# A change to a kernel

A Trainium2 kernel in raw Bass. Each change is traced through the code before it is run; then its result is given, and at the end why.

## The inputs

From the reference program:

~~~python
D_MODEL = 1024
BATCH = 1
SEQ = 256
DEPTH = 1
POOL_GROUPS = 4
POOL_WINDOWS = (2, 4, 8, 16)
POOL_GROUP_W = 128
POOL_W = POOL_GROUPS * POOL_GROUP_W
POOL_OUT_GROUP_W = D_MODEL // POOL_GROUPS
ATTN_HEADS = 16
HEAD_DIM = 64
ATTN_W = ATTN_HEADS * HEAD_DIM
Q_BLOCK = 128
N_BRANCH = 2
IN_W = POOL_W + 3 * ATTN_W + ATTN_HEADS + N_BRANCH * D_MODEL
PEER_HEADS = 8
N_KEYS = 128
N_EXPERTS = N_KEYS * N_KEYS
PEER_HALF = 128
PEER_KEY_DIM = 2 * PEER_HALF
PEER_TOPK = 16
TOK_CHUNK = 128
N_MOD = 6
EPS = 1e-6
NEG_INF = -1e30
DEPTH_2 = 2
N_A_LAYERS = DEPTH_2 // 2
N_B_LAYERS = DEPTH_2 - N_A_LAYERS
D_FF = 2816
RWKV_HEAD = 64
RWKV_HEADS = D_MODEL // RWKV_HEAD
LORA_DECAY = 64
LORA_AAA = 64
LORA_GATE = 160
RWKV_LN_EPS = 64e-5
N_SHIFT_MIX = 6
DIFF_HEAD = 64
DIFF_HEADS = D_MODEL // (2 * DIFF_HEAD)
DIFF_V_HEAD = 2 * DIFF_HEAD
NORM_EPS = 1e-6
SUBLN_EPS = 1e-5
_drawn_inputs = setup_inputs
def setup_inputs(seed=0):
    out = dict(first_inputs(seed))
    for name, value in second_inputs(seed + 1).items():
        if name != "x":
            out[name + "_2"] = value
    return out
def setup_inputs(seed=0):
    import zlib
    import numpy as np
    out = dict(_drawn_inputs(seed))
    spreads = {}
    factors = {'norm1_g': 3.675,
     'pool_scale': 4.824,
     'norm2_g': 8.656,
     'ffn_norm_2': 3.25,
     'mix_norm_2': 4.357,
     'rwkv_w1_2': 7.176,
     'rwkv_w2_2': 6.918,
     'rwkv_a0_2': 4.648,
     'rwkv_k_k_2': 64.0,
     'rwkv_k_a_2': 8.0,
     'rwkv_ln_g_2': 64.0,
     'rwkv_ln_b_2': 64.0,
     'kv_norm_2': 44.414,
     'k_norm_2': 52.389,
     'diff_q_norm_2': 64.0,
     'diff_subln_2': 64.0,
     'diff_lambda_2': 3.587}
    for name, (base, spread) in spreads.items():
        noise = np.random.default_rng([zlib.crc32(name.encode()), seed]).standard_normal(out[name].shape)
        drawn = base * np.exp(spread * noise) if base else spread * noise
        out[name] = __import__('jax').numpy.asarray(drawn.astype(out[name].dtype))
    for name, factor in factors.items():
        out[name] = (out[name] * factor).astype(out[name].dtype)
    return out
~~~

## The kernel

This version passes the check below. Parts that the changes do not touch are left out, as marked.

~~~python
import math
from contextlib import ExitStack
import concourse.bass as bass
from concourse import mybir
F32 = mybir.dt.float32
F32R = mybir.dt.float32r
U32 = mybir.dt.uint32
I32 = mybir.dt.int32
ALU = mybir.AluOpType
ACT = mybir.ActivationFunctionType
AXX = mybir.AxisListType.X
P = 128
# ... lines 13 to 15 left out
TT = T // P
WRING = 3
SLOTW = 2048
CW = SLOTW // KT
EPS = 1e-6
NEG = -1e30
HEADS, DH = 16, 64
# ... lines 23 to 30 left out
DIFF_HEADS = 8
RROWS = 12
# ... lines 33 to 35 left out
BASE, NSLOTS = {}, 0
# ... lines 37 to 50 left out
        self.engine, self.done, self.count = engine, done, 0
# ... lines 52 to 57 left out
def build_program(nc, A, out):
    ctx = ExitStack()
    with ctx:
# ... lines 61 to 63 left out
        def S(name):
            if name not in sems:
                sems[name] = ctx.enter_context(nc.semaphore(name))
            return sems[name]
# ... lines 68 to 72 left out
        hh = sb("hh", [P, KT, T], F32R)
        hl = sb("hl", [P, KT, T], F32R)
# ... lines 75 to 79 left out
        ones = sb("ones", [P, T])
# ... lines 81 to 84 left out
        half_ones = sb("half_ones", [P, 2])
# ... lines 86 to 88 left out
        stat = sb("stat", [P, 24])
        w_f = sb("w_f", [P, KT, HEADS])
        bank_pair = [ctx.enter_context(nc.psum_tensor(f"bank_pair{i}", [P, 1024], F32)) for i in range(4)]
        bank = [bank_pair[i // 2][:, i % 2 * 512:(i % 2 + 1) * 512] for i in range(8)]
# ... lines 93 to 248 left out
            def upto(self, n):
                while self.next <= min(n, NSLOTS - 1):
                    m = self.next
                    split_hi(self.act, m, m % WRING, slot_landed(m))
                    self.next += 1
# ... lines 254 to 256 left out
            def upto(self, n):
                while self.next <= min(n, NSLOTS - 1):
                    split_lo(self.dve, self.next, self.next % WRING)
                    self.next += 1
# ... lines 261 to 268 left out
        def fresh_norm(pe, n):
            if n in DEFERRED:
                return fresh(pe, "gain_hi", KT * DEFERRED.index(n), 1, f"norm{n}")
            return fresh(pe, "norm_hh", 4 * n, 2, f"norm{n}")
        def fresh_products(pe, b, wh, wl, hi, lo, mode, ready, late_low=None):
# ... lines 274 to 296 left out
        def project(pe, n, hi, lo, mode, ready=None):
            number = projection_number(n)
            b = bank[number % 2]
            wh, wl = slot_view(w_hi[n % WRING]), slot_view(w_lo[n % WRING])
            if n == 0:
                pe.wait_ge(S("w_hi"), 1)
            else:
                pe.wait_ge(S("w_lo"), n + 1)
            if number >= 2:
                pe.wait_ge(S(f"proj_free{number % 2}"), number // 2)
            if ready:
                fresh_products(pe, b, wh, wl, hi, lo, mode, ready, 0 if n == 0 else None).then_inc(S("slot_done"), 1)
                return
            for part in range(2):
                for k in range(KT):
                    for m, (wp, ap) in enumerate(((wh, hi), (wh, lo), (wl, hi))):
                        if mode == "F":
                            lhs, rhs = wp[:, k, part * P:(part + 1) * P], ap[:, k, :]
                        else:
                            lhs, rhs = ap[:, k, part * P:(part + 1) * P], wp[:, k, :]
                        mm = pe.matmul(b[:, part * CW:(part + 1) * CW], lhs, rhs, start=(k == 0 and m == 0),
                                       stop=(k == KT - 1 and m == 2))
            mm.then_inc(S("slot_done"), 1)
# ... lines 320 to 339 left out
        def norm_act(act, n, hi):
            if n > 0:
                norm_squares(act, n)
            for kp in range(4):
                act.wait_ge(S("norm_hf"), 4 * n + kp + 1)
                act.activation(hh[:, 2 * kp:2 * kp + 2, :], hf[:, 2 * kp:2 * kp + 2, :], ACT.Copy).then_inc(S("norm_hh"), 1)
        def norm_pool(pool, n):
# ... lines 347 to 355 left out
            pool.tensor_scalar(stat[:, 2:4].unsqueeze(2), ss, 1.0 / D, EPS, ALU.mult, ALU.add).then_inc(S("norm_ms"), 1)
            pool.wait_ge(S("norm_ms"), n + 1)
            pool.tensor_tensor(stat[:, 4:6], stat[:, 2:4], stat[:, 6:8], ALU.pow).then_inc(S("norm_rstd"), 1)
# ... lines 359 to 425 left out
        def gain_hi(act, n, hh_free):
            def gain(kp):
                xf_piece(act, n, kp)
                for k in (2 * kp, 2 * kp + 1):
                    act.activation(hh[:, k, :], xf[:, k, :], ACT.Copy, scale=col(GAIN[n], k)).then_inc(S("gain_hi"), 1)
# ... lines 431 to 451 left out
        def square_sum_pe(pe, n):
            pe.wait_ge(S("square_sum"), TOTALS[n])
            pe.matmul(bank[3][:, 0:T], ones[:, 0:P], square_total[:, 0:T], start=True, stop=True).then_inc(S("mean_square"), 1)
        def load_root(act):
            act.activation(root_probe, eps_column, ACT.Sqrt)
        def rms_root(act, n):
            act.wait_ge(S("mean_square"), ROOTS.index(n) + 1)
            act.activation(rms_row, bank[3][:, 0:T], ACT.Sqrt, scale=1.0 / D, bias=eps_column).then_inc(S("rms_root"), 1)
        def rms_inverse(dve, n):
            dve.wait_ge(S("rms_root"), ROOTS.index(n) + 1)
            dve.reciprocal(rms_row, rms_row).then_inc(S("rms_row"), 1)
# ... lines 463 to 680 left out
        def ffn_dve(dve, f, lo):
# ... lines 682 to 690 left out
            if norm in SUMS:
                dve.wait_ge(S("rms_root"), ROOTS.index(norm) + 1)
                dve.reciprocal(rms_column, rms_column).then_inc(S("rms_row"), 1)
# ... lines 694 to 821 left out
        def setup_pool(pool):
# ... lines 823 to 827 left out
            pool.memset(ones[:, :], 1.0).then_inc(S("consts"), 1)
# ... lines 829 to 918 left out
        def setup_dve(dve, lo):
# ... lines 920 to 922 left out
            dve.tensor_copy(c_wide, bank[4][:, 0:KT].unsqueeze(2).to_broadcast([P, KT, 32])).then_inc(S("mod_dve"), 1)
# ... lines 924 to 941 left out
        def block1_pe(pe):
# ... lines 943 to 959 left out
            def scores(p):
                if p == 1:
                    for b in range(2):
                        pe.wait_ge(S(f"proj_free{b}"), projection_number(GB0 + 4) // 2)
                elif p >= 2:
                    pe.wait_ge(S("att_exp"), 2 * p - 2)
                outs = [bank[2 - 2 * (p % 2) + e] for e in range(2)]
                for e in range(2):
                    pe.matmul(outs[e][:, 0:384], ident_r, mask_r, start=True, stop=False)
                    pe.matmul(outs[e][:, 0:384], head_choice[:, 2 * p + e:2 * p + e + 1].to_broadcast([P, P]), negf_pair,
                              start=False, stop=False)
                for qt in range(TT):
                    n_keys = P * (qt + 1)
                    for e in range(2):
                        ch = slice(DH * e, DH * (e + 1))
                        mm = pe.matmul(outs[e][:, P * qt:P * qt + n_keys], qT[ch, p, qt * P:(qt + 1) * P],
                                       kT[ch, p, 0:n_keys], start=False, stop=(qt == TT - 1))
                        if qt == TT - 1:
                            mm.then_inc(S("att_scores"), 1)
# ... lines 979 to 986 left out
            def turn(p):
                if p == 0:
                    pe.wait_ge(S("pool_mixed"), 4)
                for h in (2 * p, 2 * p + 1):
                    pe.wait_ge(S("att_p"), h + 1)
                    if h >= 2:
                        pe.wait_ge(S("att_pT"), h - 1)
                    for j in range(3):
                        mm = pe.transpose(bank[4 + h % 2][:, j * P:(j + 1) * P], att_s[h][:, j * P:(j + 1) * P],
                                          ident[:, :])
                    mm.then_inc(S("att_turned"), 1)
# ... lines 998 to 1049 left out
        def block1_act(act, hi):
# ... lines 1051 to 1061 left out
            def exps(h):
                act.wait_ge(S("att_max"), h + 1)
                if h >= 6:
                    act.wait_ge(S("att_turned"), h - 5)
                for qt in range(TT):
                    keys = slice(P * qt, P * qt + P * (qt + 1))
                    a = act.activation(att_s[h][:, keys], bank[2 - 2 * (h // 2 % 2) + h % 2][:, keys], ACT.Exp,
                                       bias=att_stat[:, h % 4, qt:qt + 1], accum_out=att_stat[:, h % 4, 2 + qt:3 + qt])
                a.then_inc(S("att_exp"), 1)
# ... lines 1071 to 1075 left out
            def y1_hi(kp):
                act.wait_ge(S("att_out"), 2 * kp + 2)
                act.activation(hh[:, 2 * kp:2 * kp + 2, :], hf[:, 2 * kp:2 * kp + 2, :], ACT.Copy).then_inc(S("y1_hi"), 1)
# ... lines 1079 to 1093 left out
        def forget_sums(dve, o):
# ... lines 1095 to 1101 left out
            dve.tensor_tensor_scan(cumf, ones[0:HEADS, :], logf, 0.0, ALU.mult, ALU.add).then_inc(S("cumf"), 1)
# ... lines 1103 to 1217 left out
        def residual_gated(dve, lo, base, gate_bc):
            tmp = big[:, 0:2 * 512].rearrange("p (b a c) -> p b a c", b=2, a=TT)
            for j in range(4):
# ... lines 1221 to 1224 left out
                dve.tensor_tensor(tmp[:, j % 2], two, gate_bc[:, j * CW:(j + 1) * CW].unsqueeze(1)
                                  .to_broadcast([P, TT, CW]), ALU.mult).then_inc(free, 1)
# ... lines 1227 to 1271 left out
        def row_landed(eng, turn):
            eng.wait_ge(S(f"row{turn % RROWS}"), 16 * (turn // RROWS + 1))
# ... lines 1274 to 1300 left out
        def peer_pe(pe):
# ... lines 1302 to 1351 left out
            for i in range(STEPS):
# ... lines 1353 to 1357 left out
                if i >= LAG and i - LAG not in DVE_ROWS:
                    r = i - LAG
                    turn, tt = v_turn(r), r // P
# ... lines 1361 to 1457 left out
        def peer_pool(pool):
            norm_pool(pool, 1)
            def gather(table, r, turn):
                slot_free(pool, turn)
                pool.indirect_dma_start(ring_rows[turn % RROWS], None, table,
                                        bass.IndirectOffsetOnAxis(ap=expert[:, r:r + 1], axis=0))\
                    .then_inc(S(f"row{turn % RROWS}"), 16)
            def final_rstd(tt):
                pool.wait_ge(S("norm_ss"), 2 + tt + 1)
                pool.tensor_scalar(stat[:, 10 + tt:11 + tt], stat[:, 8 + tt:9 + tt], 1.0 / D, EPS, ALU.mult, ALU.add)\
                    .then_inc(S("norm_ms"), 1)
                pool.wait_ge(S("norm_ms"), 2 + tt + 1)
                pool.tensor_tensor(stat[:, 12 + tt:13 + tt], stat[:, 10 + tt:11 + tt], stat[:, 6:7], ALU.pow)\
# ... lines 1471 to 1501 left out
        def name_experts(dve, o, u, picks):
# ... lines 1503 to 1512 left out
            rank = small[:, 80:96].unsqueeze(1).to_broadcast([P, count, TOPK])
            for i in range(2):
                o(dve.tensor_tensor(hot, sel_rank[:, i, picks].unsqueeze(2).to_broadcast([P, count, TOPK]), rank,
# ... lines 1516 to 1518 left out
                o(dve.tensor_tensor(hot, hot, half_if[:, e, i, :].unsqueeze(1).to_broadcast([P, count, TOPK]), ALU.mult))
# ... lines 1520 to 1528 left out
        def rank_experts(dve, o, u):
# ... lines 1530 to 1540 left out
            o(dve.tensor_tensor(grid, half_s[:, e, 0, :].unsqueeze(2).to_broadcast([P, TOPK, TOPK]),
                                half_s[:, e, 1, :].unsqueeze(1).to_broadcast([P, TOPK, TOPK]), ALU.add))
# ... lines 1543 to 1556 left out
            dve.tensor_tensor(gates[:, cols], top_s[:, late],
                              top_s[:, e * TOPK:e * TOPK + 1].to_broadcast([P, TOPK]), ALU.subtract)\
               .then_inc(S("gate_shifted"), 1)
        def peer_dve(dve, lo, o):
            norm_dve(dve, 1, None)
            def dot_product(r):
                turn = u_turn(r)
                row = ring_rows[turn % RROWS]
                row_landed(dve, turn)
                if r == P:
                    dve.wait_ge(S("h2_second"), 1)
                dve.scalar_tensor_tensor(out=row, in0=row, scalar=1.0, in1=h2tok[r // P][:, :], op0=ALU.mult, op1=ALU.mult,
                                         accum_out=dots[:, r:r + 1]).then_inc(S("u_used"), 1)
            def gate_inverse(u):
                dve.wait_ge(S("gate_exp"), u + 1)
                o(dve.reciprocal(gate_sum[:, u:u + 1], gate_sum[:, u:u + 1]))
# ... lines 1573 to 1578 left out
            def expert_row(r):
                turn = v_turn(r)
                row = ring_rows[turn % RROWS]
                row_landed(dve, turn)
                dve.wait_ge(S("v_coef"), r // GROUP + 1)
                if r == DVE_ROWS[0]:
                    v = dve.tensor_scalar(dve_sum, row, dots[:, r:r + 1], None, ALU.mult)
                else:
                    dve.wait_ge(S("v_added"), DVE_ROWS.index(r))
                    v = dve.scalar_tensor_tensor(out=dve_sum, in0=row, scalar=dots[:, r:r + 1], in1=dve_sum,
# ... lines 1589 to 1613 left out
            def final_scale(tt):
# ... lines 1615 to 1622 left out
                dve.tensor_scalar(rstd_diag[:, tt, :], ident[:, :], stat[:, 12 + tt:13 + tt], None, ALU.mult)\
# ... lines 1624 to 1732 left out
        def masks_pool(pool):
            o = pool_order[0]
            for m in (*raw_masks, head_pick[:, :, :], half_ones[:, :],
# ... lines 1736 to 1757 left out
            keep(half_ones[:, :], [[-DH, 2]], 0, 1, ALU.is_ge)
            pool.affine_select(out=half_ones[:, :], in_=half_ones[:, :], compare_op=ALU.is_ge, fill=0.0, base=DH - 1,
# ... lines 1760 to 1775 left out
        head_rstd = aux[0:HEADS // 2, SLOTW:SLOTW + 2 * T]
        def head_sums_pe(pe, i, squares):
# ... lines 1778 to 1782 left out
            mm.then_inc(S("head_sums"), 1)
        def head_spread_pe(pe, i):
            pe.wait_ge(S("head_rstd"), i + 1)
            for kp in range(4):
                for k in (2 * kp, 2 * kp + 1):
                    mm = pe.matmul(bank[4 + kp][:, (k % 2) * T:(k % 2 + 1) * T], head_rows[:, (k % 4) * P:(k % 4 + 1) * P],
                                   head_rstd[:, (k // 4) * T:(k // 4 + 1) * T], start=True, stop=True)
                mm.then_inc(S("head_spread"), 1)
        def head_root_act(act, i):
            act.wait_ge(S("head_ms"), i + 1)
            act.activation(head_rstd, head_rstd, ACT.Sqrt).then_inc(S("head_root"), 1)
        def head_inverse_dve(dve, i):
            dve.wait_ge(S("head_root"), i + 1)
            dve.reciprocal(head_rstd, head_rstd).then_inc(S("head_rstd"), 1)
        def head_guard_dve(dve, i, scale, guard, op0, op1):
            dve.wait_ge(S("head_sums"), i + 1)
            dve.tensor_scalar(head_rstd, bank[4][0:HEADS // 2, :], scale, guard, op0, op1).then_inc(S("head_ms"), 1)
# ... lines 1800 to 1806 left out
        def rwkv_pe(pe):
            pe.wait_ge(S("square_sum"), 2)
            for k in (0, 1, 4, 5, 6, 7):
                if k >= 4 and k % 2 == 0:
                    pe.wait_ge(S("mix_squares"), 4 * ROOTS.index(3) + k // 2 + 1)
                mm = pe.matmul(bank[3][:, 0:T], ones[:, 0:P], mix_squares[:, k, :], start=(k == 0), stop=(k == 7))
            mm.then_inc(S("mean_square"), 1)
            keep_warm(pe, 14)
            for n in range(RKV, RKV + 4):
                project(pe, n, hh, hl, "F", fresh(pe, "mix_hi", 0, 2, "mix_r") if n == RKV else None)
# ... lines 1817 to 1845 left out
            for n in range(RKV + 4, RKV + 8):
                project(pe, n, hh, hl, "F")
            for j in range(4):
                project(pe, RKV + 8 + j, hh, hl, "F", fresh(pe, "mix_hi", 5, 2, "mix_v") if j == 0 else None)
# ... lines 1850 to 1873 left out
            for kp in range(4):
                for k in (2 * kp, 2 * kp + 1):
                    for g in range(2):
                        ch = slice(g * DH, (g + 1) * DH)
                        mm = pe.matmul(bank[4 + kp][ch, (k % 2) * T:(k % 2 + 1) * T], ones[ch, 0:DH], scratch[ch, k, :],
# ... lines 1879 to 1891 left out
            for n in range(BASE["rwkv_o"], BASE["rwkv_o"] + 4):
                project(pe, n, hh, hl, "F", fresh(pe, "mix_out_hi", CHUNKS - 1, 4, "rwkv_y") if n == BASE["rwkv_o"] else None)
# ... lines 1894 to 2018 left out
        def wkv_products(pe, step, g):
            name, c = step
            m = wkv_matrices(c, g)
            alone = dict(start=True, stop=True, skip_group_check=True)
# ... lines 2023 to 2058 left out
            elif name == "KV":
                for j in range(4):
                    for h in range(2):
                        for w, to in enumerate((HALF[h], HALF[1 - h])):
                            mm = pe.matmul(bank[4 * g + 2 + h][to, j * DH:(j + 1) * DH], wkv_mix(c, g, h)[HALF[1 - h], j, w],
                                           values(h, j), start=(j == 0), stop=(c == 0 and j == 3), skip_group_check=True)
            elif name == "X":
                for j in range(4):
                    for h in range(2):
                        r, col = own(h, j)
                        for queries_of, to in stationaries(queries, h, j):
                            mm = pe.matmul(bank[4 * g + 2 + h][to, col], queries_of, m["S"][r, col],
                                           start=False, stop=(j == 3), skip_group_check=True)
            elif name == "V":
                for j in range(4):
                    for h in range(2):
                        r, col = own(h, j)
                        mm = pe.matmul(wkv_slot("V", g)[r, col], wkv_tok(g, h)[HALF[1 - h], col], values(h, j),
                                       start=(j == 0), stop=False, skip_group_check=True)
            elif name == "S":
                if c > 0:
                    for h in range(2):
                        pe.matmul(wkv_slot("S", g)[HALF[h], :], ident[HALF[h], HALF[h]], m["S"][HALF[h], :],
                                  start=False, stop=False, skip_group_check=True)
                for j in range(4):
                    for h in range(2):
                        r, col = own(h, j)
                        mm = pe.matmul(wkv_slot("S", g)[r, col], wkv_tok(g, h)[r, col], m["W"][r, col],
                                       start=False, stop=(j == 3), skip_group_check=True)
# ... lines 2088 to 2111 left out
        def y_root_act(act, c, groups):
            act.wait_ge(S("y_moment"), y_moment_count("sum", c, groups[0]))
            stat = y_columns(y_stat, c)[:, 4 * groups[0]:4 * groups[-1] + 4]
            act.activation(stat, stat, ACT.Sqrt, scale=1.0 / DH, bias=rwkv_eps).then_inc(S("y_root"), 1)
# ... lines 2116 to 2118 left out
        def mix_hi_act(act, c, groups):
# ... lines 2120 to 2124 left out
            act.activation(hh[:, k, c * CHUNK:(c + 1) * CHUNK], y_chunk(y_tok, c)[:, k, :], ACT.Copy).then_inc(S("mix_out_hi"), 1)
# ... lines 2126 to 2155 left out
        def wkv_pool(pool):
            o = pool_order[0]
            def gate_bias(c):
                tok = slice(c * CHUNK, (c + 1) * CHUNK)
                bonus, gate = vT[:, :, tok], gate_fm[:, :, tok]
                gain, bias = (vec[:, COL[n]:COL[n] + KT].unsqueeze(2).to_broadcast([P, KT, CHUNK]) for n in ("ln_g", "ln_b"))
# ... lines 2162 to 2166 left out
            def normed(c):
                pool.wait_ge(S("y_moment"), y_moment_count("inverse", c, 0))
                pool.tensor_tensor(y_chunk(y_tok, c), y_chunk(y_tok, c),
                                   y_columns(y_stat, c).unsqueeze(2).to_broadcast([P, KT, DH]), ALU.mult)\
# ... lines 2171 to 2178 left out
            def low_part(c):
                tok = slice(c * CHUNK, (c + 1) * CHUNK)
                pool.wait_ge(S("mix_out_hi"), c + 1)
                pool.tensor_tensor(hl[:, :, tok], y_chunk(y_tok, c), hh[:, :, tok].bitcast(F32), ALU.subtract)\
                    .then_inc(S("mix_pool"), 1)
            for c in range(CHUNKS):
                if c > 0:
                    pool.wait_ge(S("mix_pool"), (2, 4, 5)[c - 1])
                for g in range(2):
                    pool.wait_ge(S("wkv_dve"), wkv_count(WKV_DVE, "P", c, g))
                    for h in range(2):
                        r = HALF[h]
                        p = pool.tensor_tensor(wkv_matrices(c, g)["T"][r, :].rearrange("p (j n) -> p j n", j=4),
                                               wkv_mix(c, g, h)[r, :, 0], ident64[r, :].unsqueeze(1).to_broadcast([DH, 4, DH]),
# ... lines 2193 to 2216 left out
        def wkv_dve(dve):
            def heads(m):
                return m.rearrange("p (j n) -> p j n", j=4)
            for (name, c), g in WKV_DVE:
                m = wkv_matrices(c, g)
                wkv_written(dve, name, c, g)
                if name == "S":
                    after = carry[:, c * KT + 4 * g:c * KT + 4 * g + 4].unsqueeze(2).to_broadcast([P, 4, DH])
                    v = dve.tensor_tensor(heads(m["S"]), heads(wkv_slot("S", g)), after, ALU.mult)
                elif name == "DE":
                    product = heads(wkv_slot("D", g)).unsqueeze(1).to_broadcast([P, 2, 4, DH])
                    masks = low_masks.unsqueeze(2).to_broadcast([P, 2, 4, DH])
                    v = dve.tensor_tensor(low[:, 0:2 + c % 2:1 + c % 2, g * T:(g + 1) * T].rearrange("p w (j n) -> p w j n", j=4),
                                          product, masks, ALU.mult)
                elif name == "P":
                    for h in range(2):
                        v = dve.tensor_tensor(wkv_mix(c, g, h), wkv_pair(h, g),
                                              mix_masks[h].unsqueeze(1).to_broadcast([P, 4, 2, DH]), ALU.mult)
# ... lines 2235 to 2254 left out
        def y_inverse_dve(dve, c, groups):
            dve.wait_ge(S("y_root"), c + groups[0] + 1)
            stat = y_columns(y_stat, c)[:, 4 * groups[0]:4 * groups[-1] + 4]
            return dve.reciprocal(stat, stat)
        def rwkv_act(act, hi):
# ... lines 2260 to 2265 left out
            def mix_hi(i, position):
                act.wait_ge(S("mixed"), position - 1)
                act.wait_ge(S("slot_done"), RKV + 4 * i)
                act.activation(hh[:, :, :], mixed[(position - 1) % 2], ACT.Copy).then_inc(S("mix_hi"), 1)
# ... lines 2270 to 2274 left out
            def mix_r_hi(kp):
                act.wait_ge(S("mixed_r"), kp + 1)
                act.activation(hh[:, 2 * kp:2 * kp + 2, :], mixed[0][:, 2 * kp:2 * kp + 2, :], ACT.Copy)\
# ... lines 2278 to 2310 left out
            for j in range(4):
                hi.upto(RKV + 4 + j + 2)
                if j == 3:
                    act.wait_ge(S("mixed"), 5)
                    act.wait_ge(S("slot_done"), RKV + 8)
                    for kp in range(4):
                        act.activation(hh[:, 2 * kp:2 * kp + 2, :], mixed[1][:, 2 * kp:2 * kp + 2, :], ACT.Copy)\
# ... lines 2318 to 2368 left out
        def rwkv_dve(dve, lo, o):
# ... lines 2370 to 2395 left out
            def rest(i, position):
                dve.wait_ge(S("mix_hi"), i + 4)
                dve.tensor_tensor(hl[:, :, :], mixed[(position - 1) % 2], hh[:, :, :].bitcast(F32), ALU.subtract)\
# ... lines 2399 to 2420 left out
            for j in range(KT * TT):
                o(dve.tensor_tensor_scan(sums[:, j * P:(j + 1) * P], ones[:, 0:P], sig_flat[:, j * P:(j + 1) * P], 0.0,
# ... lines 2423 to 2426 left out
            o(dve.tensor_copy(chunk_mid.unsqueeze(2), chunks[:, :, CHUNK // 2 - 1:CHUNK // 2]))
            o.wait()
            o(dve.tensor_tensor(chunks, chunks, chunk_mid.unsqueeze(2).to_broadcast([P, KT * CHUNKS, CHUNK]), ALU.subtract))
# ... lines 2430 to 2479 left out
            for g in range(2):
# ... lines 2481 to 2483 left out
                dve.tensor_tensor(y_chunk(y_tok, last)[:, k], y_chunk(y_tok, last)[:, k],
                                  y_columns(y_stat, last)[:, k].unsqueeze(2).to_broadcast([P, 4, DH]), ALU.mult)\
# ... lines 2486 to 2495 left out
            for g in range(2):
                k = slice(4 * g, 4 * g + 4)
                dve.wait_ge(S("mix_out_hi"), CHUNKS + g)
                dve.tensor_tensor(hl[:, k, tok], y_chunk(y_tok, last)[:, k], hh[:, k, tok].bitcast(F32), ALU.subtract)\
# ... lines 2500 to 2503 left out
        KV, DQ = BASE["kv"], BASE["diff_q"]
        k_sh, v_sh, q_df = fm(bigs(0)), tm(bigs(1)), fm(bigs(2))
        k_squares, q_squares = fm(bigs(2)), fm(bigs(3))
        key_gain, neg_lambda, subln_gain = small[:, 128:129], small[:, 129:130], small[:, 130:131]
        def head_out(dve, n, values, j):
            b, free = evac_ready(dve, n)
            dve.tensor_tensor(values[:, 2 * j:2 * j + 2, :], b[:, :].rearrange("p (a t) -> p a t", a=2), rms_pair, ALU.mult)\
               .then_inc(free, 1)
            dve.wait_ge(free, projection_number(n) // 2 + 1)
            dve.sem_inc(S("head_scaled"), 1)
        def head_squares_act(act, values, squares, j):
            act.wait_ge(S("head_scaled"), (0 if values is k_sh else 4) + j + 1)
            act.activation(squares[:, 2 * j:2 * j + 2, :], values[:, 2 * j:2 * j + 2, :], ACT.Square)\
               .then_inc(S("head_squares"), 1)
        def kv_pe(pe):
            for j in range(8):
                project(pe, KV + j, hh, hl, "F" if j < 4 else "T", fresh_norm(pe, 5) if j == 0 else None)
                if j == 0:
                    square_sum_pe(pe, 5)
# ... lines 2523 to 2527 left out
        def kv_act(act, hi):
# ... lines 2529 to 2531 left out
            for j in range(8):
                hi.upto(KV + j + 2)
                if j < 4:
                    head_squares_act(act, k_sh, k_squares, j)
                if j == 4:
                    head_root_act(act, 1)
        def kv_dve(dve, lo, o):
# ... lines 2539 to 2547 left out
            for j in range(8):
                lo.upto(KV + j + 2)
                if j < 4:
                    head_out(dve, KV + j, k_sh, j)
# ... lines 2552 to 2557 left out
                if j == 4:
                    head_guard_dve(dve, 1, 1.0 / DH, EPS, ALU.mult, ALU.add)
                    head_inverse_dve(dve, 1)
                if j == 5:
                    o.wait()
                    head_scale_dve(dve, 1, k_sh, key_gain)
        df_s = big[:, 4 * SLOTW:4 * SLOTW + 6 * 384].rearrange("p (b c n) -> p b c n", b=3, c=2)
        df_pT = big[:, 6 * SLOTW:6 * SLOTW + 2 * 384].rearrange("p (b n) -> p b n", b=2)
# ... lines 2566 to 2571 stand in the diff
            return slice(i, i + 1)
        df_max, df_sum, df_inv = (small[:, 144 + 12 * i:156 + 12 * i].rearrange("p (b c a) -> p b c a", b=3, c=2)
                                  for i in range(3))
        df_coef = small[:, 180:186].rearrange("p (b a) -> p b a", b=3)
# ... lines 2576 to 2578 left out
        lam_exp, lam_row = aux[0:1, 384:386], aux[0:1, 386:387]
        distances = amask[:, :]
        def key_span(qt):
            return slice(P * qt, P * qt + P * (qt + 1))
        def distance_pool(pool):
            pool.wait_ge(S("xf_ready"), XF[4])
            o = pool_order[0]
            for qt in range(TT):
                o(pool.iota(distances[:, key_span(qt)], pattern=[[1, P * (qt + 1)]], base=-P * qt, channel_multiplier=-1,
                            allow_small_or_imprecise_dtypes=True))
            o.wait()
            for c0 in (0, 2 * P):
                o(pool.affine_select(out=distances[:, c0:c0 + P], in_=distances[:, c0:c0 + P], compare_op=ALU.is_ge,
                                     fill=NEG, base=0, pattern=[[-1, P]], channel_multiplier=1))
            o.wait()
            for h in range(DIFF_HEADS):
                pool.tensor_scalar(alibi[:, h, :], distances, 2.0 ** -(h + 1), None, ALU.mult).then_inc(S("distances"), 1)
# ... lines 2596 to 2598 left out
        def subln_rstd_pool(pool):
            o = pool_order[0]
            ss = o_ss.rearrange("p (a h) -> p a h", a=TT)
            for first, end in SUBLN_PARTS:
                pool.wait_ge(S("att_out"), 8 + end)
                part = ss[:, :, first:end]
                o(pool.tensor_scalar(part, part, 1.0 / (2 * DH), SUBLN_EPS, ALU.mult, ALU.add))
                o.wait()
                pool.tensor_tensor(part, part, stat[:, 6:7].unsqueeze(1).to_broadcast([P, TT, end - first]), ALU.pow)\
                    .then_inc(S("o_ms"), 1)
        def diff_pe(pe):
            def query_sums(j):
# ... lines 2611 to 2633 stand in the diff
                    ch = slice(DH * c, DH * (c + 1))
                    for qt in range(TT):
                        mm = pe.matmul(bank[2 + c][:, key_span(qt)], q_df[ch, h, qt * P:(qt + 1) * P],
                                       k_sh[ch, h, 0:P * (qt + 1)], start=True, stop=True)
                    mm.then_inc(S("att_scores"), 1)
            def turn(h):
                pe.wait_ge(S("att_p"), 16 + h + 1)
                if h >= 2:
                    pe.wait_ge(S("att_pT"), 16 + h - 1)
                for j in range(3):
                    mm = pe.transpose(bank[4 + h % 2][:, j * P:(j + 1) * P], df_s[:, h % 3, 0, j * P:(j + 1) * P],
                                      ident[:, :])
                mm.then_inc(S("att_turned"), 1)
            def values(h):
                pe.wait_ge(S("att_pT"), 16 + h + 1)
                if h >= 2:
                    pe.wait_ge(S("att_out"), 8 + h - 1)
                for qt, j, kt in ((0, 0, 0), (1, 1, 0), (1, 2, 1)):
                    mm = pe.matmul(bank[6 + h % 2][:, qt * P:(qt + 1) * P], df_pT[:, h % 2, j * P:(j + 1) * P],
                                   v_sh[:, kt, h * P:(h + 1) * P], start=(kt == 0), stop=(kt == qt))
                mm.then_inc(S("att_pv"), 1)
            def turn_out(kp):
                pe.wait_ge(S("mix_normed"), 2 + (1 if kp < 2 else kp))
                if kp < 2:
                    pe.wait_ge(S("df_masked"), 2 * DIFF_HEADS)
# ... lines 2659 to 2665 left out
            def out_half(n, half):
# ... lines 2667 to 2672 left out
                for k in range(4 * half, 4 * half + 4):
                    if k % 2 == 0:
                        pe.wait_ge(S("mix_out_hi"), CHUNKS + 1 + k // 2 + 1)
                    for m, w in enumerate((wh, wl)):
                        for part in range(2):
                            pe.matmul(b[:, part * CW:(part + 1) * CW], w[:, k, part * P:(part + 1) * P], hh[:, k, :],
                                      start=(k == 0 and m == 0 and part == 0), stop=False, skip_group_check=True)
                pe.wait_ge(S("act_split"), SPLITS["diff_y"] - 1 + half)
                for k in range(4 * half, 4 * half + 4):
                    for part in range(2):
                        mm = pe.matmul(b[:, part * CW:(part + 1) * CW], wh[:, k, part * P:(part + 1) * P], hl[:, k, :],
# ... lines 2684 to 2690 stand in the diff
                    turn_out(0)
                if 2 <= h <= DIFF_HEADS + 1:
                    turn(h - 2)
                if h == DIFF_HEADS + 1:
# ... lines 2695 to 2703 left out
            for n in (BASE["diff_o"] + 2, BASE["diff_o"] + 3):
                project(pe, n, hh, hl, "F")
        def diff_act(act, hi):
            act.wait_ge(S("xf_ready"), XF[4])
            act.dma_start(lam_rows, A["diff_lambda_2"].rearrange("o (a b) c -> o a b c", a=2)).then_inc(S("lam_loaded"), 16)
            act.wait_ge(S("lam_dve"), 1)
            act.activation(lam_exp, lam_exp, ACT.Exp).then_inc(S("lam_exp"), 1)
# ... lines 2711 to 2722 stand in the diff
                    for qt in range(TT):
                        s = df_s[:, h % 3, c, key_span(qt)]
                        a = act.activation(s, s, ACT.Exp, bias=df_max[:, h % 3, c, qt:qt + 1],
                                           accum_out=df_sum[:, h % 3, c, qt:qt + 1])
                    a.then_inc(S("att_exp"), 1)
# ... lines 2728 to 2732 left out
            def outputs(h):
# ... lines 2734 to 2736 left out
                for qt in range(TT):
                    src, inv = bank[6 + h % 2][:, qt * P:(qt + 1) * P], df_inv[:, h % 3, 0, qt:qt + 1]
                    act.activation(o_tok[:, qt, h * P:(h + 1) * P], src, ACT.Copy, scale=inv)
                    a = act.activation(df_junk[:, h % 2, qt, :], src, ACT.Square, scale=inv,
                                       accum_out=o_ss[:, qt * DIFF_HEADS + h:qt * DIFF_HEADS + h + 1])
                a.then_inc(S("att_out"), 1)
            def out_hi(kp):
# ... lines 2744 to 2750 stand in the diff
                    out_hi(0)
                if 2 <= h <= DIFF_HEADS + 1:
                    copy_out(h - 2)
                if h == DIFF_HEADS + 1:
# ... lines 2755 to 2760 left out
        def diff_dve(dve, lo, o):
# ... lines 2762 to 2765 left out
            dve.tensor_reduce(lam_exp, lam_products, AXX, ALU.add).then_inc(S("lam_dve"), 1)
            gain_lo(dve, 7)
            dve.wait_ge(S("lam_exp"), 1)
            dve.scalar_tensor_tensor(out=lam_row, in0=lam_exp[:, 1:2], scalar=-LAM_INIT, in1=lam_exp[:, 0:1],
# ... lines 2770 to 2788 stand in the diff
                        dve.wait_ge(S("att_turned"), 16 + h - 2)
                    for qt in range(TT):
                        span = key_span(qt)
                        v = dve.scalar_tensor_tensor(out=df_s[:, h % 3, c, span], in0=bank[2 + c][:, span],
                                                     scalar=q_rstd[:, q_column(qt, h, c)], in1=alibi[:, h, span],
                                                     op0=ALU.mult, op1=ALU.add)
                    v.then_inc(S("df_masked"), 1)
                for c in range(2):
                    dve.wait_ge(S("df_masked"), 2 * h + c + 1)
                    for qt in range(TT):
                        v = dve.tensor_reduce(df_max[:, h % 3, c, qt:qt + 1], df_s[:, h % 3, c, key_span(qt)], AXX,
                                              ALU.max, negate=True)
                    v.then_inc(S("att_max"), 1)
            def combine(h):
                dve.wait_ge(S("att_exp"), 16 + 2 * h + 2)
                if h >= 3:
                    dve.wait_ge(S("att_out"), 8 + h - 2)
                o(dve.reciprocal(df_inv[:, h % 3, :, :], df_sum[:, h % 3, :, :]))
                o.wait()
                o(dve.scalar_tensor_tensor(out=df_coef[:, h % 3, :], in0=df_sum[:, h % 3, 0, :], scalar=neg_lambda,
                                           in1=df_inv[:, h % 3, 1, :], op0=ALU.mult, op1=ALU.mult))
                o.wait()
                for qt in range(TT):
                    s0, s1 = (df_s[:, h % 3, c, key_span(qt)] for c in range(2))
                    v = dve.scalar_tensor_tensor(out=s0, in0=s1, scalar=df_coef[:, h % 3, qt:qt + 1], in1=s0,
                                                 op0=ALU.mult, op1=ALU.add)
                v.then_inc(S("att_p"), 1)
            o4 = bigs(7).rearrange("p (a h c) -> p a h c", a=TT, h=DIFF_HEADS)
            rstd = o_ss.rearrange("p (a h) -> p a h", a=TT)
            def normalise(i):
# ... lines 2819 to 2821 left out
                dve.tensor_tensor(o4[:, :, heads, :], o4[:, :, heads, :],
                                  rstd[:, :, heads].unsqueeze(3).to_broadcast([P, TT, end - first, 2 * DH]), ALU.mult)\
                   .then_inc(S("mix_normed"), 1)
            def out_lo(kp):
                dve.wait_ge(S("mix_out_hi"), CHUNKS + 1 + kp + 1)
                v = dve.scalar_tensor_tensor(out=hl[:, 2 * kp:2 * kp + 2, :], in0=turned_out(kp), scalar=subln_gain,
# ... lines 2828 to 2834 stand in the diff
                    normalise(0)
                if h >= 1:
                    combine(h - 1)
            out_lo(0)
            out_lo(1)
            normalise(1)
            lo.upto(DQ + 6)
# ... lines 2842 to 2866 left out
        def _(pool):
# ... lines 2868 to 2874 left out
            lora_tail_load(pool)
            rwkv_pool(pool)
            squares_pool(pool, 4)
# ... lines 2878 to 2883 stand in the diff
        def _(act):
            hi = HiStream(act)
            setup_act(act)
            block1_act(act, hi)
# ... lines 2888 to 2939 left out
~~~

## The check

Each version is built for the chip and then run in the instruction-level simulator with its race detector on. The run must end, and the outputs must be finite and agree with the reference within bounds. A version can fail by a data race, a semaphore race, a deadlock, NaN or inf, wrong values, a read of memory that it has not written, or a refusal by the build. The simulator fills memory that was never written with NaN and refuses most reads of bytes that still belong to an earlier tile. The race detector takes semaphore waits and drains, with what follows from them, as order. Queue order serves between TensorE's matmuls and transposes, except in the row-tile case below; on another engine it does not order a compute instruction's write after an earlier compute instruction's read, whatever the distance. It also counts as data races, when nothing orders them, two engines on one PSUM bank and 32-partition quadrant, reads included; two matmuls from different row tiles of one tiling mode into one bank and quadrant; and two Pool instructions in which different Q7 cores both read or both write the same 16 partitions, the cores being counted from each operand's start partition. A wait on an engine's compute instruction covers its earlier compute instructions. Most reads of SBUF or PSUM bytes last written under another tensor's name are refused, padding included.

## Change 1, to the kernel above

~~~diff
--- before.py
+++ after.py
@@ -2566,6 +2566,15 @@
         df_junk = big[:, 5 * SLOTW + 512:5 * SLOTW + 512 + 2 * 2 * P].rearrange("p (b a n) -> p b a n", b=2, a=TT)
         o_tok = tm(bigs(7))
         q_rstd = small[:, 0:2 * TT * DIFF_HEADS]
+        QUERY_SUMS, EARLY_SCORES = 448, 3
+        def query_columns(row, j):
+            return row.rearrange("p (a m) -> p a m", a=TT)[:, :, 4 * j:4 * j + 4]
+        def query_rstd_pool(pool):
+            for j in range(4):
+                part = query_columns(q_rstd, j)
+                pool.wait_ge(S("head_ms"), 2 + j + 1)
+                pool.tensor_tensor(part, part, stat[:, 6:7].unsqueeze(1).to_broadcast([P, TT, 4]), ALU.pow)\
+                    .then_inc(S("head_rstd"), 1)
         alibi = aux[:, 2560:2560 + DIFF_HEADS * 384].rearrange("p (h n) -> p h n", h=DIFF_HEADS)
         def q_column(qt, h, c):
             i = (qt * DIFF_HEADS + h) * 2 + c
@@ -2611,23 +2620,12 @@
                 pe.wait_ge(S("head_squares"), 8 + j + 1)
                 for k in (2 * j, 2 * j + 1):
                     for qt in range(TT):
-                        i = (qt * DIFF_HEADS + k) * 2
-                        mm = pe.matmul(bank[4][:, i:i + 2], q_squares[:, k, qt * P:(qt + 1) * P], half_ones[:, :],
-                                       start=(k == 0 and qt == 0), stop=(k == 7 and qt == 1), skip_group_check=True)
-                if j == 3:
-                    mm.then_inc(S("head_sums"), 1)
-            for n in range(DQ, DQ + 4):
-                project(pe, n, hh, hl, "F", fresh_norm(pe, 7) if n == DQ else None)
-                if n == DQ:
-                    square_sum_pe(pe, 7)
-                    pe.wait_ge(S("lam_dve"), 2)
-                    pe.matmul(bank[2][:, 0:1], ones[0:1, 0:P], lam_row, start=True, stop=True).then_inc(S("lam_column"), 1)
-                else:
-                    query_sums(n - DQ - 1)
-            query_sums(3)
-            pe.wait_ge(S("lam_dve"), 3)
-            pe.wait_ge(S("head_scaled"), 8)
+                        i = QUERY_SUMS + (qt * DIFF_HEADS + k) * 2
+                        mm = pe.matmul(bank[3][:, i:i + 2], q_squares[:, k, qt * P:(qt + 1) * P], half_ones[:, :],
+                                       start=True, stop=True)
+                mm.then_inc(S("head_sums"), 1)
             def scores(h):
+                pe.wait_ge(S("head_scaled"), 4 + h // 2 + 1)
                 for c in range(2):
                     if h >= 1:
                         pe.wait_ge(S("df_masked"), 2 * h - 1 + c)
@@ -2684,7 +2682,19 @@
                                        start=False, stop=(k == KT - 1), skip_group_check=True)
                 if half == 1:
                     mm.then_inc(S("slot_done"), 1)
-            for h in range(DIFF_HEADS + 3):
+            for n in range(DQ, DQ + 4):
+                project(pe, n, hh, hl, "F", fresh_norm(pe, 7) if n == DQ else None)
+                if n == DQ:
+                    square_sum_pe(pe, 7)
+                    pe.wait_ge(S("lam_dve"), 2)
+                    pe.matmul(bank[2][:, QUERY_SUMS:QUERY_SUMS + 1], ones[0:1, 0:P], lam_row, start=True, stop=True)\
+                      .then_inc(S("lam_column"), 1)
+                else:
+                    query_sums(n - DQ - 1)
+                    scores(n - DQ - 1)
+            turn(0)
+            query_sums(3)
+            for h in range(EARLY_SCORES, DIFF_HEADS + 3):
                 if h < DIFF_HEADS:
                     scores(h)
                 if h == DIFF_HEADS + 1:
@@ -2711,12 +2721,6 @@
             gain_hi(act, 7, DQ - 2)
             hi.upto(DQ + 2)
             rms_root(act, 7)
-            for j in range(4):
-                hi.upto(DQ + j + 2)
-                head_squares_act(act, q_df, q_squares, j)
-            act.wait_ge(S("head_ms"), 3)
-            act.activation(q_rstd, q_rstd, ACT.Sqrt).then_inc(S("head_root"), 1)
-            hi.upto(DQ + 6)
             def exps(h):
                 for c in range(2):
                     act.wait_ge(S("att_max"), 16 + 2 * h + c + 1)
@@ -2744,7 +2748,13 @@
                 act.wait_ge(S("mix_turned"), 2 * CHUNKS + kp + 1)
                 act.activation(hh[:, 2 * kp:2 * kp + 2, :], turned_out(kp), ACT.Copy,
                                scale=subln_gain).then_inc(S("mix_out_hi"), 1)
-            for h in range(DIFF_HEADS + 3):
+            for j in range(4):
+                hi.upto(DQ + j + 2)
+                if j >= 2:
+                    exps(j - 2)
+                head_squares_act(act, q_df, q_squares, j)
+            hi.upto(DQ + 6)
+            for h in range(2, DIFF_HEADS + 3):
                 if h < DIFF_HEADS:
                     exps(h)
                 if h == DIFF_HEADS + 1:
@@ -2770,19 +2780,12 @@
                                      op0=ALU.add, op1=ALU.subtract).then_inc(S("lam_dve"), 1)
             lo.upto(DQ + 2)
             rms_inverse(dve, 7)
-            for j in range(4):
-                lo.upto(DQ + j + 2)
-                head_out(dve, DQ + j, q_df, j)
-            dve.wait_ge(S("lam_column"), 1)
-            dve.tensor_copy(neg_lambda, bank[2][:, 0:1]).then_inc(S("lam_dve"), 1)
-            dve.wait_ge(S("head_sums"), 3)
-            dve.tensor_scalar(q_rstd, bank[4][:, 0:2 * TT * DIFF_HEADS], 1.0 / DH, EPS, ALU.mult, ALU.add)\
-               .then_inc(S("head_ms"), 1)
-            dve.wait_ge(S("head_root"), 3)
-            dve.reciprocal(q_rstd, q_rstd).then_inc(S("head_rstd"), 1)
-            dve.wait_ge(S("distances"), DIFF_HEADS)
-            dve.wait_ge(S("head_rstd"), 3)
+            def query_mean(j):
+                dve.wait_ge(S("head_sums"), 2 + j + 1)
+                dve.tensor_scalar(query_columns(q_rstd, j), query_columns(bank[3][:, QUERY_SUMS:QUERY_SUMS + 32], j),
+                                  1.0 / DH, EPS, ALU.mult, ALU.add).then_inc(S("head_ms"), 1)
             def mask_max(h):
+                dve.wait_ge(S("head_rstd"), 2 + h // 2 + 1)
                 for c in range(2):
                     dve.wait_ge(S("att_scores"), 16 + 2 * h + c + 1)
                     if h >= 3:
@@ -2828,7 +2831,26 @@
                                              in1=hh[:, 2 * kp:2 * kp + 2, :].bitcast(F32), op0=ALU.mult, op1=ALU.subtract)
                 if kp % 2:
                     v.then_inc(S("act_split"), 1)
-            for h in range(DIFF_HEADS + 1):
+            head_out(dve, DQ, q_df, 0)
+            dve.wait_ge(S("lam_column"), 1)
+            dve.tensor_copy(neg_lambda, bank[2][:, QUERY_SUMS:QUERY_SUMS + 1]).then_inc(S("lam_dve"), 1)
+            lo.upto(DQ + 3)
+            query_mean(0)
+            head_out(dve, DQ + 1, q_df, 1)
+            dve.wait_ge(S("distances"), DIFF_HEADS)
+            mask_max(0)
+            lo.upto(DQ + 4)
+            query_mean(1)
+            head_out(dve, DQ + 2, q_df, 2)
+            mask_max(1)
+            head_out(dve, DQ + 3, q_df, 3)
+            query_mean(2)
+            combine(0)
+            mask_max(2)
+            query_mean(3)
+            combine(1)
+            lo.upto(DQ + 5)
+            for h in range(EARLY_SCORES, DIFF_HEADS + 1):
                 if h < DIFF_HEADS:
                     mask_max(h)
                 else:
@@ -2878,6 +2900,7 @@
             distance_pool(pool)
             squares_pool(pool, 5)
             squares_pool(pool, 7)
+            query_rstd_pool(pool)
             subln_rstd_pool(pool)
             squares_pool(pool, 8)
         @block.scalar
~~~

### Trace

1. The hunks in diff order.
- Hunk 1 adds `QUERY_SUMS, EARLY_SCORES = 448, 3`, `query_columns`, and `query_rstd_pool` (Pool pow on four slices of `q_rstd`, semaphores `head_ms` and `head_rstd`).
- Hunk 2 moves the query sums from bank 4 to `bank[3]` columns 448:480, with start and stop on every matmul and one `head_sums` per j. It removes PE's waits on `lam_dve` 3 and `head_scaled` 8, and gives `scores` its own `head_scaled` wait.
- Hunk 3 interleaves projections DQ..DQ+3 with `query_sums` and `scores(0..2)`, moves the lambda column to bank 2 column 448, and puts `turn(0)` and `query_sums(3)` before a loop from h=3.
- Hunks 4 and 5 drop ACT's Sqrt and interleave `exps(0)`, `exps(1)` with `head_squares_act`; the ACT loop starts at 2.
- Hunk 6 replaces the single DVE mean by `query_mean(j)` and adds a `head_rstd` wait to `mask_max`.
- Hunk 7 interleaves `head_out`, `query_mean`, `mask_max` and `combine` on DVE.
- Hunk 8 calls `query_rstd_pool` after `squares_pool(pool, 7)`.

2. Indices. `q_rstd` is 32 columns; `rearrange("p (a m) -> p a m", a=TT)` with TT=2 gives m=16. The matmul column is (qt*8+k)*2 with k in (2j, 2j+1), so within a token half the columns are 4j..4j+3, exactly `[:, :, 4*j:4*j+4]`. For j=3, qt=1 the last pair starts at 448+30, ending at 480, inside the 512-column bank. The indices close.

3. Does start=True in `query_sums` harm the scores in bank 3? Scores occupy 0:128 and 128:384, each a single start/stop matmul. By the Trainium skill's PSUM page a first matmul clears bits over the bank, not data, and no group is open across these matmuls. The values are not harmed by that.

4. Operands and counts on Pool. Its pow touches `q_rstd` and `stat` in SBUF only; DVE moves the PSUM sums. Two earlier rounds left `head_sums`, `head_ms` and `head_rstd` at 2. Round j makes them 3+j. `mask_max(h)` waits 2+h//2+1: 3 for h=0, 4 for h=2, 6 for h=7, matching the round holding chunk h. The Pool increment for j follows DVE's `head_ms`, and DVE's own earlier `head_rstd` increments precede that, so no mixed increments meet one wait.

5. Deadlock, first trips. PE: project DQ, `square_sum_pe`, lambda matmul, project DQ+1, `query_sums(0)` (needs `head_squares` 9), `scores(0)` (needs `head_scaled` 5). DVE's `head_out(DQ)` gives `head_scaled` 5, ACT's squares(0) gives `head_squares` 9, and DVE waits `lam_column` already issued. `query_mean(0)` then needs `head_sums` 3, which comes. `mask_max(0)` needs `head_rstd` 3 from Pool and `att_scores` 17, 18; both come.

6. Deadlock, middle and last. `query_sums(2)` needs `head_squares` 11; ACT does `exps(0)` first, needing `att_max` 17, 18 from `mask_max(0)`, which DVE does before `head_out(DQ+2)`. PE `turn(0)` needs `att_p` 17 from `combine(0)`, which follows `query_mean(2)`; that needs only `query_sums(2)`, earlier on PE. `query_sums(3)` needs `head_squares` 12: ACT does `exps(1)` after `mask_max(1)`, then squares(3) after `head_out(DQ+3)`, both earlier on DVE. `mask_max(3)` waits `att_turned` 17, given by `turn(0)`. The loops from 3 on PE and DVE continue with `turn(1)` and `combine(2)`; ACT continues at `exps(2)`, `copy_out(0)`. No cycle appears in the printed lines; the ring's slot waits are left out.

7. Bank 3, `query_mean(0)` against `scores(0)`. PE issues `query_sums(0)`, whose last matmul gives `head_sums` 3, and then `scores(0)`. DVE's `query_mean(0)` waits `head_sums` 3 and reads `bank[3][:, 448:480]` on all partitions. `scores(0)` with c=1 writes `bank[2 + c]`, also bank 3, on all partitions. Is the write held until the read is done? The waits in `scores(0)` are `pe.wait_ge(S("head_scaled"), 4 + h // 2 + 1)`, value 5, and `if h >= 1:` before the `df_masked` wait, which does not apply at h=0. Value 5 comes from `head_out(dve, DQ, q_df, 0)`, earlier on DVE than `query_mean(0)`. No `head_ms` wait exists on PE. The read and the write are unordered, in one bank and all four quadrants; disjoint columns do not help, because the PSUM page keys the collision on bank × quadrant.

8. Could something earlier on PE carry the order? It would have to wait on a signal issued after `query_mean(0)`, but `query_mean(0)` itself waits for `query_sums(0)`, and between that and the bank 3 matmul stand only the `head_scaled` wait and the bank 2 matmuls. So nothing can; the gap follows from the printed code alone.

9. Bank 2, lambda column. DVE copies `bank[2][:, QUERY_SUMS:QUERY_SUMS + 1]` after `head_out(DQ)`. `scores(0)` with c=0 writes bank 2. The old `pe.wait_ge(S("lam_dve"), 3)` is removed. `scores(0)` is reached through `head_scaled` 5 and `head_squares` 9, both rooted in `head_out(DQ)`, before the copy. No printed wait orders the pair: a second conflict, though the intervening projection makes it distant in time.

10. Bank 3, later trips. `query_sums(1)` waits only `head_squares` 10, rooted in `head_out(DQ+1)`, while DVE's `mask_max(0)` reading bank 3 comes after that `head_out`. The `df_masked` waits of `scores(1)` come after `query_sums(1)`. The projection of DQ+2 needs `w_lo` DQ+3 (from `lo.upto(DQ + 2)`) and bank evacuations, neither following `mask_max(0)`. The same holds for `query_sums(2)` against `mask_max(1)`, and for `query_sums(3)` against `mask_max(2)`, since `combine(0)` precedes the latter.

11. Other moves. ACT's `rms_root(act, 7)` reads bank 3 before `head_squares_act(0)` in the same queue, and `query_sums(0)` waits `head_squares` 9, whose wait covers the earlier ACT read. `neg_lambda` is written by DVE before `mask_max(0)`; its `df_masked` waits cover that write before `combine(0)`. These close.

12. Weighing: values, indices and counts are sound and no printed deadlock exists. The unordered pair of step 7 is present on every schedule as missing order, and in time the two accesses follow the same `head_sums` increment closely. Steps 9 and 10 add pairs of the same kind. The forecast is a data race by PSUM bank conflict, with `query_mean(0)` against `scores(0)` in bank 3 the strongest and the bank 2 copy next.

Verdict before the run: it fails with a data race (chance of passing: 4 in 100).

### Result

The version failed with a data race.

~~~text
PsumBankConflict: PSUM bank conflict (core 0): PE WRITE(bank_pair1) and the earlier DVE READ(bank_pair1) both use PSUM bank 2, partitions 0-31, and nothing orders them: the earlier instruction is DVE instruction #1586 and engine PE is only synchronized with DVE instructions through #1585.
Prior Instruction I-7904 : DVE TensorCopy wait:S[lam_column]>=1 out=[dt.float32@small_set+129:[[256, 128], [1, 1]]] in=[dt.float32@bank_pair1_set+448:[[1024, 128], [1, 1]]]  update:S[lam_dve]++1
Current Instruction I-15934 :  PE Matmult wait:S[head_scaled]>=5 out=[dt.float32@bank_pair1_set:[[1024, 128], [1, 128]]] in=[dt.float32@big_set:[[16384, 64], [1, 128]], dt.float32@big_set+4096:[[16384, 64], [1, 128]]] start_tensor_calc=True stop_tensor_calc=True tile_size=(64, 128) tile_position=(0, 0) 
~~~

## Trying a fix

Step 9 found it: DVE #1586 copies bank 2 column 448; PE's `head_scaled` 5 covers only #1585. Restore `lam_dve` 3. For steps 7 and 10, move the query sums to bank 7, idle until `values(1)`; `head_out` and `turn(0)` order their reuse.

~~~diff
--- before.py
+++ after.py
@@ -2622,5 +2622,5 @@
                     for qt in range(TT):
                         i = QUERY_SUMS + (qt * DIFF_HEADS + k) * 2
-                        mm = pe.matmul(bank[3][:, i:i + 2], q_squares[:, k, qt * P:(qt + 1) * P], half_ones[:, :],
+                        mm = pe.matmul(bank[7][:, i:i + 2], q_squares[:, k, qt * P:(qt + 1) * P], half_ones[:, :],
                                        start=True, stop=True)
                 mm.then_inc(S("head_sums"), 1)
@@ -2692,4 +2692,5 @@
                 else:
                     query_sums(n - DQ - 1)
+                    pe.wait_ge(S("lam_dve"), 3)
                     scores(n - DQ - 1)
             turn(0)
@@ -2783,5 +2784,5 @@
             def query_mean(j):
                 dve.wait_ge(S("head_sums"), 2 + j + 1)
-                dve.tensor_scalar(query_columns(q_rstd, j), query_columns(bank[3][:, QUERY_SUMS:QUERY_SUMS + 32], j),
+                dve.tensor_scalar(query_columns(q_rstd, j), query_columns(bank[7][:, QUERY_SUMS:QUERY_SUMS + 32], j),
                                   1.0 / DH, EPS, ALU.mult, ALU.add).then_inc(S("head_ms"), 1)
             def mask_max(h):
~~~

The lambda copy needs only `head_out(DQ)` and an issued matmul, so its wait cannot deadlock. In bank 7, `query_mean(0)` and `query_mean(1)` precede the `head_out` that releases the next sums; `combine(0)` through `turn(0)` covers `query_mean(2)`, and `combine(1)` through `turn(1)` covers `query_mean(3)` before `values(1)`. Bank 3 then holds scores guarded by `df_masked`. A left-out user of bank 7 or an earlier reader of reused SBUF could still conflict; both seem unlikely. Chance of passing: 84 in 100.

The patched version passed the check.

The run confirms both moves together, not either alone; the patched version was not run on a chip. It cures the fault by real order and a separate bank. `scores(0)` gives up its overlap with the lambda copy, and the sums give up bank 3. That bank 7 is "idle until `values(1)`" rests partly on left-out lines. Copying before `head_out(dve, DQ, q_df, 0)` would let the existing `head_scaled` wait cover the copy.

## Why change 1 failed

The rule, from the check and the PSUM page, is bank × quadrant: disjoint columns of one bank still conflict. Before the change, `pe.wait_ge(S("lam_dve"), 3)` stood before all scores and protected the lambda copy, while the query sums and their mean used bank 4, apart from the score banks.

A chip does not arbitrate such overlap: the PSUM page reports an error and wrong reads. For the named pair a projection lies between, so actual overlap is unlikely; for `query_mean(0)` against `scores(0)` it is likely. Not run.

The trace in hindsight. Step 9 decided it.

Step 12 ranked the bank 3 pair as "the strongest and the bank 2 copy next". The check stopped on bank 2 first: `scores(0)` runs c=0 before c=1, and the check asks for order, not closeness in time.

The pairs of steps 7 and 10 were not reached by the failing run; they follow from the printed waits. The patched version has none of them, as the sums sit in bank 7.

The deadlock closing in steps 5 and 6 rested partly on left-out ring waits. The patched version keeps that interleaving, with one more PE wait, and ends, which settles it for that version.

To carry over. When a change starts PE work earlier and drops a blanket wait, check each access by another engine to a PSUM bank that the early matmuls write, by bank and quadrant rather than columns. Where nothing else orders the two, check that a wait left over counts that access or an event ordered after it.
